# A change to a kernel

A Trainium2 kernel in Tile for eight cores. Each change is traced through the code before it is run; then its result is given, and at the end why.

## The reference

~~~python
import jax, jax.numpy as jnp
from jax import lax
import numpy as np
D_MODEL = 1024
BATCH = 1
SEQ = 512
DEPTH = 1
CHUNK = 64
PLE_DIM = 256
HEAD_DIM = 64
SWA_HEADS = 8
SWA_KV_HEADS = 2
SWA_GROUP = SWA_HEADS // SWA_KV_HEADS
WINDOW = 128
SWA_BLOCK = WINDOW
FOX_HEADS = 8
FOX_BLOCK = 128
D_FF = 4 * D_MODEL
N_BRANCH = 2
RMS_EPS = 1e-6
SWA_Q = SWA_HEADS * HEAD_DIM
SWA_KV = SWA_KV_HEADS * HEAD_DIM
FOX_W = FOX_HEADS * HEAD_DIM
GATE_W = N_BRANCH * D_MODEL
SPLIT_POINTS = tuple(np.cumsum([SWA_Q, SWA_KV, SWA_KV, FOX_W, FOX_W, FOX_W, FOX_HEADS]).tolist())
D_IN = SPLIT_POINTS[-1] + GATE_W
kernel_name = "hybrid_swa_sink_fox_gated_block"
def alibi_slopes(n_heads):
    return jnp.asarray(np.array([2.0 ** (-8.0 * (h + 1) / n_heads) for h in range(n_heads)], dtype=np.float32))
def rms_norm(x, g):
    x32 = x.astype(jnp.float32)
    y = x32 * lax.rsqrt(jnp.mean(jnp.square(x32), axis=-1, keepdims=True) + RMS_EPS)
    return (y * g.astype(jnp.float32)).astype(x.dtype)
def sliding_window_attention(q, k, v, sinks):
    B, S = q.shape[0], q.shape[1]
    nb = S // SWA_BLOCK
    SB = SWA_BLOCK
    qb = q.reshape(B, nb, SB, SWA_KV_HEADS, SWA_GROUP, HEAD_DIM)
    kb = k.reshape(B, nb, SB, SWA_KV_HEADS, HEAD_DIM)
    vb = v.reshape(B, nb, SB, SWA_KV_HEADS, HEAD_DIM)
    def band(t):
        prev = jnp.pad(t[:, :-1], ((0, 0), (1, 0), (0, 0), (0, 0), (0, 0)))
        return jnp.concatenate([prev, t], axis=2)
    k_band, v_band = band(kb), band(vb)
    s = jnp.einsum('bnqkgd,bnskd->bnkgqs', qb, k_band).astype(jnp.float32) * (HEAD_DIM ** -0.5)
    qi = jnp.arange(SB)[:, None] + SB
    si = jnp.arange(2 * SB)[None, :]
    chunk_diff = qi // CHUNK - si // CHUNK
    band_ok = (chunk_diff >= 0) & (chunk_diff <= WINDOW // CHUNK)
    real_key = (jnp.arange(nb)[:, None, None] > 0) | (si >= SB)[None]
    mask = band_ok[None] & real_key
    slopes = alibi_slopes(SWA_HEADS).reshape(SWA_KV_HEADS, SWA_GROUP)
    alibi = -slopes[:, :, None, None] * jnp.abs(qi - si).astype(jnp.float32)
    s = jnp.where(mask[None, :, None, None], s + alibi[None, None], -jnp.inf)
    sink = jnp.broadcast_to(sinks.astype(jnp.float32).reshape(SWA_KV_HEADS, SWA_GROUP)[None, None, :, :, None, None],
                            s.shape[:-1] + (1,))
    probs = jax.nn.softmax(jnp.concatenate([s, sink], axis=-1), axis=-1)[..., :-1]
    out = jnp.einsum('bnkgqs,bnskd->bnqkgd', probs.astype(v.dtype), v_band)
    return out.reshape(B, S, SWA_Q)
def forgetting_attention(q, k, v, f_logit):
    B, S = q.shape[0], q.shape[1]
    nb = S // FOX_BLOCK
    log_f = jax.nn.log_sigmoid(f_logit.astype(jnp.float32))
    c = jnp.cumsum(log_f, axis=1)
    c_k = c.transpose(0, 2, 1)
    kh = k.transpose(0, 2, 1, 3)
    vh = v.transpose(0, 2, 1, 3)
    q_blocks = q.reshape(B, nb, FOX_BLOCK, FOX_HEADS, HEAD_DIM).transpose(1, 0, 3, 2, 4)
    c_blocks = c.reshape(B, nb, FOX_BLOCK, FOX_HEADS).transpose(1, 0, 3, 2)
    k_pos = jnp.arange(S)
    scale = HEAD_DIM ** -0.5
    def one_block(args):
        qb, cq, n = args
        s = jnp.einsum('bhqd,bhsd->bhqs', qb, kh).astype(jnp.float32) * scale
        s = s + cq[..., None] - c_k[:, :, None, :]
        q_pos = n * FOX_BLOCK + jnp.arange(FOX_BLOCK)
        s = jnp.where((k_pos[None, :] <= q_pos[:, None])[None, None], s, -jnp.inf)
        probs = jax.nn.softmax(s, axis=-1)
        return jnp.einsum('bhqs,bhsd->bhqd', probs.astype(vh.dtype), vh)
    out = lax.map(one_block, (q_blocks, c_blocks, jnp.arange(nb, dtype=jnp.int32)))
    return out.transpose(1, 0, 3, 2, 4).reshape(B, S, FOX_W)
def setup_float32(seed: int = 0) -> dict:
    key = jax.random.key(0)
    ks = jax.random.split(key, 18)
    def dense(k, fan_in, fan_out):
        return jax.random.normal(k, (DEPTH, fan_in, fan_out), jnp.float32) * fan_in ** -0.5
    def gain(k, shape):
        return 1.0 + 0.02 * jax.random.normal(k, shape, jnp.float32)
    return {
        "x": jax.random.normal(ks[0], (BATCH, SEQ, D_MODEL), jnp.float32),
        "p": jax.random.normal(ks[1], (DEPTH, BATCH, SEQ, PLE_DIM), jnp.float32),
        "g_mix": gain(ks[2], (DEPTH, D_MODEL)),
        "w_in": dense(ks[3], D_MODEL, D_IN),
        "b_forget": 3.0 + 0.5 * jax.random.normal(ks[4], (DEPTH, FOX_HEADS), jnp.float32),
        "swa_sinks": 0.5 * jax.random.normal(ks[5], (DEPTH, SWA_HEADS), jnp.float32),
        "w_br_swa": dense(ks[6], SWA_Q, D_MODEL),
        "w_br_fox": dense(ks[7], FOX_W, D_MODEL),
        "w_mix_out": dense(ks[8], D_MODEL, D_MODEL),
        "g_mlp": gain(ks[9], (DEPTH, D_MODEL)),
        "w_ff1": dense(ks[10], D_MODEL, D_FF),
        "w_ff2": dense(ks[11], D_FF, D_MODEL),
        "g_ple": gain(ks[12], (DEPTH, D_MODEL)),
        "w_ple_gate": dense(ks[13], D_MODEL, D_MODEL),
        "w_ple_proj": dense(ks[14], PLE_DIM, D_MODEL),
        "g_final": gain(ks[15], (D_MODEL,)),
    }
def reference_float32(x, p, g_mix, w_in, b_forget, swa_sinks, w_br_swa, w_br_fox, w_mix_out,
              g_mlp, w_ff1, w_ff2, g_ple, w_ple_gate, w_ple_proj, g_final):
    B, S = x.shape[0], x.shape[1]
    h = x
    for i in range(DEPTH):
        u = rms_norm(h, g_mix[i])
        z = u @ w_in[i]
        q_a, k_a, v_a, q_b, k_b, v_b, f_b, gate_logits = jnp.split(z, SPLIT_POINTS, axis=-1)
        y_a = sliding_window_attention(
            q_a.reshape(B, S, SWA_HEADS, HEAD_DIM),
            k_a.reshape(B, S, SWA_KV_HEADS, HEAD_DIM),
            v_a.reshape(B, S, SWA_KV_HEADS, HEAD_DIM),
            swa_sinks[i]) @ w_br_swa[i]
        y_b = forgetting_attention(
            q_b.reshape(B, S, FOX_HEADS, HEAD_DIM),
            k_b.reshape(B, S, FOX_HEADS, HEAD_DIM),
            v_b.reshape(B, S, FOX_HEADS, HEAD_DIM),
            f_b + b_forget[i]) @ w_br_fox[i]
        gates = jax.nn.sigmoid(gate_logits).reshape(B, S, N_BRANCH, D_MODEL)
        mixed = gates[:, :, 0] * y_a + gates[:, :, 1] * y_b
        h = h + mixed @ w_mix_out[i]
        u = rms_norm(h, g_mlp[i])
        h = h + jnp.square(jax.nn.relu(u @ w_ff1[i])) @ w_ff2[i]
        ple_gate = jax.nn.sigmoid(rms_norm(h, g_ple[i]) @ w_ple_gate[i])
        h = h + ple_gate * (p[i] @ w_ple_proj[i])
    return rms_norm(h, g_final)
_drawn_inputs = setup_float32
def setup_float32(seed=0):
    import zlib
    import numpy as np
    out = dict(_drawn_inputs(seed))
    spreads = {}
    factors = {'g_mix': 7.913,
     'swa_sinks': 8.0,
     'g_mlp': 9.432,
     'g_ple': 200.0,
     'g_final': 23.847,
     'p': 8.0,
     'w_ple_gate': 8.0,
     'w_ple_proj': 8.0}
    for name, (base, spread) in spreads.items():
        noise = np.random.default_rng([zlib.crc32(name.encode()), seed]).standard_normal(out[name].shape)
        drawn = base * np.exp(spread * noise) if base else spread * noise
        out[name] = __import__('jax').numpy.asarray(drawn.astype(out[name].dtype))
    for name, factor in factors.items():
        out[name] = (out[name] * factor).astype(out[name].dtype)
    return out
def setup_inputs():
    return {k: jnp.asarray(v).astype(jnp.bfloat16) for k, v in setup_float32(0).items()}
def reference(**inputs):
    out = reference_float32(**{k: v.astype(jnp.float32) for k, v in inputs.items()})
    return jax.tree.map(lambda v: v.astype(jnp.bfloat16), out)
~~~

## The kernel

This version passes the check below.

~~~python
import concourse.bass as bass
from concourse import mybir
from concourse.libnrt import PhysicalAddress, get_dma_mask_from_physical, logical_to_physical_core_id
from concourse.masks import make_identity
BF = mybir.dt.bfloat16
F16 = mybir.dt.float16
F32 = mybir.dt.float32
AF = mybir.ActivationFunctionType
ALU = mybir.AluOpType
AX = mybir.AxisListType
ET = mybir.EngineType
ALL8 = ("core_a", "core_b", "hbm")
GROUPS = [list(range(8))]
EPS = 1e-6
NEG = -1e30
LNEXP = "natural_log_exp_and_others"
SIGM = "sigmoid_and_others"
def input_shard_spec():
    return {
        "p": (None, None, ALL8, None),
        "x": (None, ALL8, None),
        "b_forget": (None, ALL8),
        "swa_sinks": (None, ALL8),
        "w_ff1": (None, None, ALL8),
        "w_ff2": (None, ALL8, None),
    }
def kernel(tc, ins, outs):
    nc = tc.nc
    with (
        tc.sbuf_pool(name="sb", bufs=1) as sb,
        tc.sbuf_pool(name="wk", bufs=3) as wk,
        tc.psum_pool(name="ps", bufs=1) as pp,
        tc.manual_schedule(engines={ET.PE, ET.Activation, ET.DVE, ET.SP}),
    ):
        body(tc, nc, ins, outs[0], sb, wk, pp)
def body(tc, nc, ins, out, sb, wk, pp):
    V, S, G, T, D = nc.vector, nc.scalar, nc.gpsimd, nc.tensor, nc.sync
    def psA(name, dt=F32, shape=(128, 512)):
        return pp.tile(list(shape), dt, name=name, tag="A", bufs=4)
    def psB(name, dt=F32, shape=(128, 512)):
        return pp.tile(list(shape), dt, name=name, tag="B", bufs=2)
    def psC(name, dt=F32, shape=(128, 512)):
        return pp.tile(list(shape), dt, name=name, tag="C", bufs=2)
    def after(later, earlier):
        tc.add_manual_dep(later.ins, earlier.ins.name,
                          mybir.DependencyInfo(mybir.DependencyClass.Sync, mybir.DependencyReason.DATA),
                          reason="order of loads")
        return later
    S.preload_act_table_set(LNEXP)
    xo = sb.tile([64, 1024], BF, name="xo")
    S.dma_start(out=xo[:], in_=ins["x"][0])
    w_in = ins["w_in"][0].rearrange("(k p) n -> p k n", p=128)
    wf8 = sb.tile([128, 8, 8], BF, name="wf8")
    S.dma_start(out=wf8[:], in_=w_in[:, :, 2304:2312])
    graw = sb.tile([8, 4, 128], BF, name="graw")
    gnames = ("g_mix", "g_mlp", "g_ple", "g_final")
    def load_g(i):
        src = ins[gnames[i]][:] if i == 3 else ins[gnames[i]][0]
        return (S if i < 2 else D).dma_start(out=graw[:, i, :], in_=src.rearrange("(k p) -> k p", p=128))
    load_g(0)
    load_g(1)
    bfo = sb.tile([128, 1], BF, name="bfo")
    wbr = sb.tile([128, 8, 1024], BF, name="wbr", tag="big16")
    def load_br(h):
        D.dma_start(out=wbr[0:64, h:h + 2, :], in_=ins["w_br_swa"][0, h * 64:(h + 2) * 64].rearrange("(h d) n -> d h n", d=64))
        D.dma_start(out=wbr[64:128, h:h + 2, :], in_=ins["w_br_fox"][0, h * 64:(h + 2) * 64].rearrange("(h d) n -> d h n", d=64))
    pid = D.partition_id()
    QA, QB, KA, KB = (sb.tile([128, 512], F16, name=nm) for nm in ("QA", "QB", "KA", "KB"))
    sph = sb.tile([128, 4, 128], F16, name="sph")
    vz = sb.tile([128, 4, 3, 64], F16, name="vz")
    sinkc = sb.tile([128, 1], BF, name="sinkc")
    wq = sb.tile([128, 8, 128], BF, name="wq")
    wkk = sb.tile([128, 8, 128], BF, name="wkk")
    wv = sb.tile([128, 8, 128], BF, name="wv")
    wf = sb.tile([128, 8, 1], BF, name="wf")
    wg = sb.tile([128, 8, 256], BF, name="wg")
    kv = (pid // 4) * 64
    D.dma_start(out=wq[:, :, 0:64], in_=w_in[:, :, bass.ds(pid * 64, 64)])
    D.dma_start(out=wq[:, :, 64:128], in_=w_in[:, :, bass.ds(pid * 64 + 768, 64)])
    D.dma_start(out=wkk[:, :, 0:64], in_=w_in[:, :, bass.ds(kv + 512, 64)])
    D.dma_start(out=wkk[:, :, 64:128], in_=w_in[:, :, bass.ds(pid * 64 + 1280, 64)])
    zero = sb.tile([128, 512], BF, name="zero")
    V.memset(zero[:], 0.0)
    slopes = sb.tile([128, 8], F32, name="slopes")
    for h in range(8):
        V.memset(slopes[:, h:h + 1], 2.0 ** (-(h + 1)))
    islopes = sb.tile([128, 8], F32, name="islopes")
    for h in range(8):
        V.memset(islopes[:, h:h + 1], 2.0 ** (h + 1))
    pid_s = S.partition_id()
    myslope = sb.tile([128, 1], F32, name="myslope")
    onesb = sb.tile([128, 128], BF, name="onesb")
    V.memset(onesb[:], 1.0)
    eps = sb.tile([128, 1], F32, name="eps")
    V.memset(eps[:], EPS)
    ramp = sb.tile([128, 32], BF, name="ramp")
    V.tensor_tensor_scan(ramp[:], onesb[:, 0:32], zero[:, 0:32], 0.0, op0=ALU.add, op1=ALU.add)
    rampT = sb.tile([128, 32], BF, name="rampT")
    V.transpose(rampT[:], ramp[:])
    idb = sb.tile([128, 128], BF, name="idb")
    V.memset(idb[:], 0.0)
    for i in range(4):
        r = slice(32 * i, 32 * i + 32)
        V.tensor_tensor(idb[r, r], ramp[r, :], rampT[r, :], op=ALU.is_equal)
    def warm(n, w=512, ps=None):
        t = (ps or psB)("warm")
        for _ in range(n):
            T.matmul(t[:, 0:w], zero[:, 0:128], zero[:, 0:w], start=True, stop=True)
    warm(40, 64)
    xops = [psA("xops", BF, (128, 4, 64)) for _ in range(2)]
    for k in range(8):
        T.transpose(xops[k // 4][:, k % 4, :], xo[:, k * 128:(k + 1) * 128], idb[0:64, 0:64])
    gps = psC("gps", BF, (128, 4, 8))
    gT = sb.tile([128, 32], F32, name="gT")
    T.transpose(gps[:, 0, :], graw[:, 0, :], idb[0:8, 0:8])
    V.tensor_copy(gT[:, 0:8], gps[:, 0, :])
    def gB(i, k0, k1, w=64):
        return gT[:, 8 * i + k0:8 * i + k1].unsqueeze(2).to_broadcast([128, k1 - k0, w])
    def rstd_tail(sp, nm):
        ln = sb.tile([128, 64], F32, name="ln" + nm)
        S.activation(ln[:], sp[:], AF.Ln, bias=eps[:], scale=1.0 / 1024)
        r = sb.tile([128, 64], F32, name="r" + nm)
        S.activation(r[:], ln[:], AF.Exp, scale=-0.5)
        return r
    def stat_mm(sp, sq, k0, k1):
        for k in range(k0, k1):
            T.matmul(sp[:], onesb[:], sq[:, k, :], start=k == 0, stop=k == 7)
    H = ((0, 4), (4, 8))
    UA = ((0, 1), (1, 2), (2, 4), (4, 6), (6, 8))
    PIECES = ((0, 1), (1, 3), (3, 8))
    def norm_mul(nm, hg, r, pieces):
        u = []
        for i, (a, b) in enumerate(pieces):
            t = sb.tile([128, b - a, 64], F16, name=f"{nm}{i}")
            last = V.tensor_tensor(t[:], hg[:, a:b, :], r[:].unsqueeze(1).to_broadcast([128, b - a, 64]), op=ALU.mult)
            u.append(t)
        return u, last
    def gather_u(u, nm, tag, pieces):
        res = []
        for i, (a, b) in enumerate(pieces):
            t = sb.tile([128, b - a, 8, 64], F16, name=f"{nm}{i}", tag=f"{tag}{i}")
            with tc.collective(replica_groups=GROUPS, shared_outs=[t[:]], sems=1, stream=f"{nm}{i}") as cc:
                (recv,) = cc.sems
                inc = cc.remote_dma_broadcast_einops(t[:], u[i][:], remote_sem=recv, repeat="R p k f -> S p k R f")
                cc.wait_inc(recv, inc, acquire=[t[:]])
            res += [t[:, k] for k in range(b - a)]
        return res
    sq1 = sb.tile([128, 8, 64], BF, name="sq1")
    xg = sb.tile([128, 8, 64], F32, name="xg")
    ssp1 = psC("ssp1", F32, (128, 64))
    for i, (a, b) in enumerate(H):
        S.activation(sq1[:, a:b], xops[i][:], AF.Square)
        V.tensor_tensor(xg[:, a:b], xops[i][:], gB(0, a, b), op=ALU.mult)
        warm(1 if i else 3, 128)
        stat_mm(ssp1, sq1, a, b)
    r1 = rstd_tail(ssp1, "1")
    S.copy(myslope[:], slopes[:, bass.ds(pid_s, 1)])
    myislope = sb.tile([128, 1], F32, name="myislope")
    S.copy(myislope[:], islopes[:, bass.ds(pid_s, 1)])
    S.copy(wf[:], wf8[:, :, bass.ds(pid_s, 1)])
    xT = sb.tile([128, 8, 64], BF, name="xT")
    for i, (a, b) in enumerate(H):
        S.copy(xT[:, a:b], xops[i][:])
    u1, last_u1 = norm_mul("u1", xg, r1, UA)
    warm(18, 128)
    T.transpose(gps[:, 1, :], graw[:, 1, :], idb[0:8, 0:8])
    warm(2, 128)
    V.tensor_copy(gT[:, 8:16], gps[:, 1, :])
    ua = gather_u(u1, "ua", "ua", UA)
    def load_w(t, ap, k0, k1, dep=None, cs=slice(None)):
        r = ap.rearrange("(k p) n -> p k n", p=128)
        i = D.dma_start(out=t[:, k0:k1, cs], in_=r[:, k0:k1, cs])
        if dep is not None:
            after(i, dep)
    after(D.dma_start(out=bfo[:], in_=ins["b_forget"][:, :].to_broadcast([128, 1])), last_u1)
    (D.dma_start(out=wv[:, :, 0:64], in_=w_in[:, :, bass.ds(kv + 640, 64)]))
    D.dma_start(out=wv[:, :, 64:128], in_=w_in[:, :, bass.ds(pid * 64 + 1792, 64)])
    D.dma_start(out=sinkc[:], in_=ins["swa_sinks"][:, :].to_broadcast([128, 1]))
    for i in range(2):
        D.dma_start(out=wg[:, i * 4:i * 4 + 4, :], in_=w_in[:, i * 4:i * 4 + 4, bass.ds(pid * 256 + 2312, 256)])
    for i in range(2, 4):
        load_g(i)
    po = sb.tile([64, 256], BF, name="po")
    for h in range(0, 8, 2):
        load_br(h)
    wmix = sb.tile([128, 8, 1024], BF, name="wmix")
    for k in range(4):
        load_w(wmix, ins["w_mix_out"][0], k, k + 1)
    load_w(wmix, ins["w_mix_out"][0], 4, 5, cs=slice(0, 256))
    tri = sb.tile([128, 512], F16, name="tri")
    G.memset(tri[:], 1.0)
    G.affine_select(out=tri[:], in_=tri[:], compare_op=ALU.is_ge, fill=0.0, base=0,
                    pattern=[[1, 512]], channel_multiplier=-1)
    cmask = sb.tile([128, 128], BF, name="cmask")
    G.memset(cmask[:], 0.0)
    G.affine_select(out=cmask[:], in_=cmask[:], compare_op=ALU.is_ge, fill=NEG, base=0,
                    pattern=[[-1, 128]], channel_multiplier=1)
    dist = sb.tile([128, 256], F32, name="dist")
    G.iota(dist[:], [[-1, 256]], base=128, channel_multiplier=1, allow_small_or_imprecise_dtypes=True)
    idh = sb.tile([128, 128], F16, name="idh")
    V.tensor_copy(idh[:], idb[:])
    idq = sb.tile([128, 128], F16, name="idq")
    V.tensor_scalar(idq[:], idb[:], 1.0 / 256, None, op0=ALU.mult)
    dmask = sb.tile([128, 257], BF, name="dmask")
    V.scalar_tensor_tensor(dmask[:, 0:256], dist[:], -1.0, dist[:], op0=ALU.mult, op1=ALU.min)
    V.memset(dmask[0:64, 192:256], NEG)
    V.memset(dmask[64:128, 0:64], NEG)
    dslope = sb.tile([128, 128], BF, name="dslope")
    V.tensor_scalar(dslope[:], idb[:], myslope[:], None, op0=ALU.mult)
    losel = sb.tile([64, 1], F32, name="losel")
    V.memset(losel[:], 0.0)
    V.memset(losel[0:2, :], -1.0)
    V.memset(losel[0:1, :], 0.0)
    V.memset(sph[:], 0.0)
    G.memset(QB[0:64, :], 0.0)
    G.memset(QB[0:3, :], 1.0)
    G.memset(QA[64:128, :], 0.0)
    G.memset(KA[64:128, :], 0.0)
    G.memset(vz[:, :, 1, :], 0.0)
    LAND = ((1, 2), (2, 3), (3, 5), (5, 7), (7, 8))
    land = [sb.tile([64, b - a, 1024], BF, name=f"land{a}") for a, b in LAND]
    for t in land:
        G.memset(t[:], 0.0)
    qp = psA("qp")
    kp = psA("kp")
    def qk_mm(w, p, k0, k1):
        for k in range(k0, k1):
            T.matmul(p[:], w[:, k, :], ua[k], start=k == 0, stop=k == 7)
    def f_mm():
        for t in range(4):
            for k in range(8):
                T.matmul(fps[:, t:t + 1], ua[k][:, 2 * t:2 * t + 2, :], wf[:, k, :], start=k == 0, stop=k == 7)
    vps = {}
    def v_mm(i):
        p = psB("vps", F32, (128, 2, 128))
        for t in range(2):
            for k in range(8):
                T.matmul(p[:, t, :], ua[k][:, 4 * i + 2 * t:4 * i + 2 * t + 2, :], wv[:, k, :], start=k == 0, stop=k == 7)
        vps[i] = p
    def evac_half(eng, t, p, r, sc=1.0):
        r = slice(64 * r, 64 * r + 64)
        if eng is S:
            S.activation(t[r, :], p[r, :], AF.Copy, scale=sc)
        else:
            V.tensor_scalar(t[r, :], p[r, :], sc, None, op0=ALU.mult)
    fps = psC("fps", F32, (128, 4))
    lf, na, sp = (sb.tile([128, 4], F32, name=nm) for nm in ("lf", "na", "sp"))
    def sp_in():
        V.tensor_scalar(lf[:], fps[:], bfo[:], None, op0=ALU.add)
        V.scalar_tensor_tensor(na[:], lf[:], -1.0, lf[:], op0=ALU.mult, op1=ALU.min)
    def sp_act():
        S.activation(na[:], na[:], AF.Exp)
        S.activation(na[:], na[:], AF.Ln, bias=1.0)
    def sp_hi():
        V.scalar_tensor_tensor(sp[:], lf[:], 0.0, na[:], op0=ALU.min, op1=ALU.subtract)
        V.tensor_scalar(sph[:, :, 0:2], sp[:].unsqueeze(2).to_broadcast([128, 4, 2]), -1.0, None, op0=ALU.mult)
        V.scalar_tensor_tensor(sph[:, :, 2], sp[:], -1.0, sph[:, :, 0], op0=ALU.mult, op1=ALU.subtract)
    def v_out(eng, i):
        (S.copy if eng is S else V.tensor_copy)(vz[:, 2 * i:2 * i + 2, 0:3:2, :],
                                                vps[i][:].rearrange("p t (h d) -> p t h d", h=2))
    cps = psC("cps")
    chi = sb.tile([64, 512], F16, name="chi")
    def dec_mm():
        for t in range(4):
            T.matmul(cps[:, t * 128:512], sph[:, t, :], tri[:, 0:512 - t * 128], start=t == 0, stop=t == 3)
    def c_hi():
        S.copy(chi[:], cps[0:64, :])
    def c_lo():
        V.scalar_tensor_tensor(KB[0:64, :], chi[:], losel[:], cps[0:64, :], op0=ALU.mult, op1=ALU.add)
    oTs = []
    def oT_init(i):
        t = psC("oT")
        T.matmul(t[:, 256 * i:256 * i + 256], zero[:, 0:128], zero[:, 0:256], start=True, stop=False, skip_group_check=True)
        oTs.append(t)
    oS = sb.tile([128, 512], F16, name="oS")
    gsend = sb.tile([128, 2, 512], F16, name="gsend")
    class Unit:
        def __init__(self, half, n):
            self.half, self.n = half, n
            self.kb0 = (n - 1 if n else 0) if half == 0 else 0
            self.nk = n + 1 - self.kb0
            self.w = self.nk * 128
        def scores(self):
            qs = slice(self.n * 128, (self.n + 1) * 128)
            ks = slice(self.kb0 * 128, (self.n + 1) * 128)
            w = self.w
            s = self.s = psA("s")
            if self.half == 0:
                T.matmul(s[:, 0:w + 1], dslope[:], dmask[:, 256 - w:257], start=True, stop=False)
                T.matmul(s[:, 0:w], QA[:, qs], KA[:, ks], start=False, stop=True)
                self.we = w + 1
            else:
                T.matmul(s[:, 0:w], QB[:, qs], KB[:, ks], start=True, stop=False)
                T.matmul(s[:, w - 128:w], idb[:], cmask[:], start=False, stop=True)
                self.we = w
        def rmax(self):
            self.nm = wk.tile([128, 1], F32, name="nm", bufs=6)
            V.tensor_reduce(self.nm[:], self.s[:, 0:self.we], axis=AX.X, op=ALU.max, negate=True)
        def exp(self):
            self.P = wk.tile([128, 513], F16, name="P", bufs=6)
            self.rs = wk.tile([128, 1], F32, name="rs", bufs=6)
            S.activation(self.P[:, 0:self.we], self.s[:, 0:self.we], AF.Exp, bias=self.nm[:], accum_out=self.rs[:])
        def recip(self):
            self.rc = wk.tile([128, 1], F32, name="rc", bufs=8)
            V.reciprocal(self.rc[:], self.rs[:])
        def diag(self, eng):
            self.dr = wk.tile([128, 128], F16, name="dr", bufs=8)
            eng.tensor_scalar(self.dr[:], idh[:], self.rc[:], None, op0=ALU.mult)
        def trans(self):
            self.pt = psB("pt")
            for j in range(self.nk):
                T.matmul(self.pt[:, j * 128:(j + 1) * 128], self.P[:, j * 128:(j + 1) * 128], self.dr[:], start=True, stop=True)
        def evac(self, eng):
            self.PT = wk.tile([128, 512], F16, name="PT", bufs=8)
            (S.copy if eng is S else V.tensor_copy)(self.PT[:, 0:self.w], self.pt[:, 0:self.w])
        def pv(self):
            h, n = self.half, self.n
            for j in range(self.nk):
                T.matmul(oTs[n // 2][:, n * 128:(n + 1) * 128], vz[:, self.kb0 + j, h:h + 2, :],
                         self.PT[:, j * 128:(j + 1) * 128], start=False, stop=False, skip_group_check=True)
    gall = sb.tile([128, 2, 8, 64], F16, name="gall")
    def gate_act(b, gp):
        r = S.activation(gsend[:, b, :], gp[:], AF.Sigmoid)
        dst = gall[:, b]
        with tc.collective(replica_groups=GROUPS, shared_outs=[dst], sems=1, stream=f"g{b}") as cc:
            (recv,) = cc.sems
            inc = cc.remote_dma_broadcast_einops(dst, gsend[:, b, :], remote_sem=recv, rearrange="R p (S f) -> S p R f")
            cc.wait_inc(recv, inc, acquire=[dst])
        return r
    A = [Unit(0, n) for n in range(4)]
    B = [Unit(1, n) for n in range(4)]
    oT_init(0)
    gp = [None, None]
    def gate_part(b, k0, k1):
        if gp[b] is None:
            gp[b] = psA("gp")
        for k in range(k0, k1):
            T.matmul(gp[b][:], wg[:, k, b * 128:(b + 1) * 128], ua[k], start=k == 0, stop=k == 7)
    qk_mm(wq, qp, 0, 1)
    qk_mm(wkk, kp, 0, 1)
    qk_mm(wq, qp, 1, 2)
    qk_mm(wkk, kp, 1, 2)
    qk_mm(wq, qp, 2, 4)
    qk_mm(wkk, kp, 2, 4)
    qk_mm(wkk, kp, 4, 6)
    qk_mm(wq, qp, 4, 6)
    f_mm()
    qk_mm(wq, qp, 6, 8)
    sp_in()
    qk_mm(wkk, kp, 6, 8)
    sp_act()
    evac_half(S, QB, qp, 1, 0.125)
    v_mm(0)
    sp_hi()
    V.tensor_scalar(dmask[:, 256:257], sinkc[:], myislope[:], None, op0=ALU.mult)
    evac_half(S, KA, kp, 0)
    evac_half(S, QA, qp, 0, 0.125)
    dec_mm()
    v_out(V, 0)
    evac_half(S, KB, kp, 1)
    A[0].scores()
    A[3].scores()
    c_hi()
    A[0].rmax()
    A[2].scores()
    A[3].rmax()
    A[1].scores()
    A[0].exp()
    v_mm(1)
    c_lo()
    A[3].exp()
    A[2].rmax()
    B[1].scores()
    A[3].recip()
    A[1].rmax()
    A[2].exp()
    B[3].scores()
    A[3].diag(G)
    v_out(V, 1)
    oT_init(1)
    A[1].exp()
    B[1].rmax()
    gate_part(1, 0, 2)
    A[2].recip()
    B[3].rmax()
    B[1].exp()
    A[2].diag(G)
    A[3].trans()
    B[2].scores()
    A[3].evac(S)
    gate_part(1, 2, 4)
    A[1].recip()
    B[1].recip()
    B[2].rmax()
    B[3].exp()
    A[1].diag(G)
    A[2].trans()
    gate_part(0, 0, 2)
    A[0].recip()
    B[1].diag(V)
    A[0].diag(G)
    B[2].exp()
    A[2].evac(V)
    B[1].trans()
    B[0].scores()
    B[3].recip()
    A[1].trans()
    B[1].evac(S)
    B[3].diag(G)
    gate_part(1, 4, 6)
    B[0].rmax()
    A[1].evac(S)
    B[2].recip()
    B[2].diag(V)
    B[0].exp()
    A[0].trans()
    B[1].pv()
    B[3].trans()
    A[0].evac(S)
    B[0].recip()
    A[2].pv()
    S.preload_act_table_set(SIGM)
    A[1].pv()
    B[3].evac(V)
    B[0].diag(G)
    B[2].trans()
    gate_part(1, 6, 8)
    B[2].evac(V)
    B[0].trans()
    B[3].pv()
    B[0].evac(V)
    A[3].pv()
    B[2].pv()
    last_g = gate_act(1, gp[1])
    B[0].pv()
    A[0].pv()
    gate_part(0, 2, 4)
    last_o = V.tensor_copy(oS[:, 256:512], oTs[1][:, 256:512])
    last_o = S.copy(oS[:, 0:256], oTs[0][:, 0:256])
    oall = sb.tile([128, 8, 64], F16, name="oall")
    with tc.collective(replica_groups=GROUPS, shared_outs=[oall[:]], sems=1, stream="o") as cc:
        (recv,) = cc.sems
        inc = cc.remote_dma_broadcast_einops(oall[:], oS[:], remote_sem=recv, rearrange="R p (S f) -> S p R f")
        cc.wait_inc(recv, inc, acquire=[oall[:]])
    gate_part(0, 4, 6)
    gate_part(0, 6, 8)
    last_g = gate_act(0, gp[0])
    S.preload_act_table_set(LNEXP)
    load_w(wmix, ins["w_mix_out"][0], 4, 6, last_o, slice(256, 1024))
    load_w(wmix, ins["w_mix_out"][0], 6, 7, last_g)
    load_w(wmix, ins["w_mix_out"][0], 5, 6, cs=slice(0, 256))
    load_w(wmix, ins["w_mix_out"][0], 7, 8)
    D.dma_start(out=po[:], in_=ins["p"][0, 0])
    HM = ((0, 2), (2, 5), (5, 8))
    mp = []
    def mp_init(i):
        a, b = HM[i]
        p = (psA if i == 2 else psB)("mp", F32, (128, b - a, 64))
        T.matmul(p[:], idb[:], xT[:, a:b, :], start=True, stop=False, skip_group_check=True)
        mp.append(p)
    mp_init(0)
    t1 = sb.tile([128, 8, 64], F16, name="t1")
    t2 = sb.tile([128, 8, 64], F16, name="t2")
    mixed = sb.tile([128, 8, 64], F16, name="mixed")
    for a, b in H:
        ya = psA("ya", F32, (128, 4, 64))
        yb = psA("yb", F32, (128, 4, 64))
        for m in range(a, b):
            ms = slice(m * 128, (m + 1) * 128)
            for h in range(8):
                T.matmul(ya[:, m - a, :], wbr[0:64, h, ms], oall[0:64, h, :], start=h == 0, stop=h == 7)
                T.matmul(yb[:, m - a, :], wbr[64:128, h, ms], oall[64:128, h, :], start=h == 0, stop=h == 7)
        def by_core(t):
            return t.rearrange("p (r b) f -> p r b f", b=2)
        gv = gall[:].rearrange("p b r f -> p r b f")
        for e in (slice(1, 2), slice(0, 1)) if a == 0 else (slice(0, 2),):
            for t, y, c in ((t1, ya, 0), (t2, yb, 4)):
                V.tensor_tensor(by_core(t[:, a:b])[:, :, e], by_core(y[:])[:, :, e],
                                gv[:, c + a // 2:c + b // 2, e], op=ALU.mult)
        V.tensor_tensor(mixed[:, a:b], t1[:, a:b], t2[:, a:b], op=ALU.add)
    mp_init(1)
    mp_init(2)
    def proj64(p, w, src, k0, k1, m0=0, m1=8):
        for m in range(m0, m1):
            for k in range(k0, k1):
                T.matmul(p[:, m - m0, :], w[:, k, m * 128:(m + 1) * 128], src[:, k, :], start=k == k0, stop=k == k1 - 1)
    w1 = sb.tile([128, 8, 512], BF, name="w1")
    for k in range(0, 8, 2):
        load_w(w1, ins["w_ff1"][0], k, k + 2, last_g if k == 0 else None)
    def mix_mm(i, k0, k1):
        a, b = HM[i]
        for m in range(a, b):
            for k in range(k0, k1):
                T.matmul(mp[i][:, m - a, :], wmix[:, k, m * 128:(m + 1) * 128], mixed[:, k, :], start=False, stop=False,
                         skip_group_check=True)
    h1 = sb.tile([128, 8, 64], F16, name="h1")
    hg1 = sb.tile([128, 8, 64], F32, name="hg1")
    sq2 = sb.tile([128, 8, 64], BF, name="sq2")
    ssp2 = psC("ssp2", F32, (128, 64))
    for k0, k1 in ((0, 4), (4, 6), (6, 7), (7, 8)):
        for i in (1, 2, 0) if k0 == 4 else range(3):
            mix_mm(i, k0, k1)
    pops = psC("pops", BF, (128, 2, 72))
    for i in range(2):
        T.transpose(pops[:, i, 64:72], graw[:, 2 + i, :], idb[0:8, 0:8])
    for k in range(2):
        T.transpose(pops[:, k, 0:64], po[:, k * 128:(k + 1) * 128], idb[0:64, 0:64])
    a, b = HM[0]
    V.tensor_copy(h1[:, a:b], mp[0][:])
    V.tensor_tensor(sq2[:, a:b], h1[:, a:b], h1[:, a:b], op=ALU.mult)
    for i in (1, 2):
        a, b = HM[i]
        S.activation(sq2[:, a:b], mp[i][:], AF.Square)
    for i in range(3):
        a, b = HM[i]
        V.tensor_tensor(hg1[:, a:b], mp[i][:], gB(1, a, b), op=ALU.mult)
    feats = [k for i in (1, 0, 2) for k in range(*HM[i])]
    warm(1, 128, ps=psA)
    for k in feats:
        T.matmul(ssp2[:], onesb[:], sq2[:, k, :], start=k == feats[0], stop=k == feats[-1])
    warm(8, ps=psA)
    r2 = rstd_tail(ssp2, "2")
    u2, last_u2 = norm_mul("u2", hg1, r2, PIECES)
    for i in (1, 2):
        a, b = HM[i]
        S.copy(h1[:, a:b], mp[i][:])
    V.tensor_copy(gT[:, 16:32].rearrange("p (i k) -> p i k", i=2), pops[:, :, 64:72])
    poT = sb.tile([128, 2, 64], BF, name="poT")
    V.tensor_copy(poT[:], pops[:, :, 0:64])
    ub = gather_u(u2, "ub", "ub", PIECES)
    w2 = sb.tile([128, 4, 1024], BF, name="w2")
    for k in range(4):
        load_w(w2, ins["w_ff2"][0], k, k + 1, last_u2 if k == 0 else None)
    wproj = sb.tile([128, 2, 1024], BF, name="wproj")
    load_w(wproj, ins["w_ple_proj"][0], 0, 2)
    wple = sb.tile([128, 8, 1024], BF, name="wple", tag="big16")
    for k in range(8):
        load_w(wple, ins["w_ple_gate"][0], k, k + 1)
    aT = sb.tile([128, 4, 512], F16, name="aT")
    fp = [psA("fp") for _ in range(4)]
    for k0, k1 in PIECES[:-1]:
        for m in range(4):
            for k in range(k0, k1):
                T.matmul(fp[m][:], w1[:, k, m * 128:(m + 1) * 128], ub[k], start=k == 0, stop=False)
    for m in range(4):
        for k in range(PIECES[-1][0], 8):
            T.matmul(fp[m][:], w1[:, k, m * 128:(m + 1) * 128], ub[k], start=False, stop=k == 7)
        rl = wk.tile([128, 512], F16, name="rl")
        S.activation(rl[:], fp[m][:], AF.Relu, scale=1.0 / 16)
        V.tensor_tensor(aT[:, m, :], rl[:], rl[:], op=ALU.mult)
    CH = [(0, 2), (2, 4), (4, 6), (6, 7), (7, 8)]
    recvs = []
    h2 = sb.tile([128, 8, 64], F16, name="h2")
    hg2 = sb.tile([128, 8, 64], F32, name="hg2")
    sq3 = sb.tile([128, 8, 64], BF, name="sq3")
    ssp3 = psC("ssp3", F32, (128, 64))
    def ff2_mm(dp, m, k0, k1, t0=0, t1=512):
        for k in range(k0, k1):
            T.matmul(dp[:], w2[:, k, m * 128:(m + 1) * 128], aT[:, k, t0:t1], start=k == 0, stop=k == 3)
    def ff2_chunk(c):
        a, b = CH[c]
        n = b - a
        ds_ = wk.tile([128, n, 512], F16, name=f"ds{n}", bufs=3 if n == 2 else 2)
        if c == 4:
            for f, t0, t1 in ((V.tensor_copy, 0, 256), (V.tensor_copy, 256, 384), (S.copy, 384, 512)):
                dp = psA("dp", F32, (128, t1 - t0))
                ff2_mm(dp, a, 0, 4, t0, t1)
                f(ds_[:, 0, t0:t1], dp[:])
        elif c == 0:
            dps = [psA("dp") for _ in range(2)]
            for k0, k1 in ((0, 3), (3, 4)):
                for m in range(2):
                    ff2_mm(dps[m], m, k0, k1)
            V.tensor_copy(ds_[:, 0, :], dps[0][:])
            S.copy(ds_[:, 1, :], dps[1][:])
        else:
            for m in range(a, b):
                dp = psA("dp")
                ff2_mm(dp, m, 0, 4)
                if m % 2 or m == 6:
                    S.copy(ds_[:, m - a, :], dp[:])
                else:
                    V.tensor_copy(ds_[:, m - a, :], dp[:])
        dr_ = wk.tile([128, 8, n, 64], F16, name=f"drr{n}", bufs=3 if n == 2 else 2)
        with tc.collective(replica_groups=GROUPS, shared_outs=[dr_[:]], sems=1, stream=f"d{c}") as cc:
            (recv,) = cc.sems
            inc = cc.remote_dma_broadcast_einops(dr_[:], ds_[:], remote_sem=recv, rearrange="R p m (S f) -> S p R m f")
            cc.wait_inc(recv, inc, acquire=[dr_[:]])
        recvs.append(dr_)
    def sum_chunk_dve(c):
        a, b = CH[c]
        src = recvs[c]
        n = 8
        while n > 2:
            n //= 2
            t = wk.tile([128, n, b - a, 64], F16, name=f"tree{n}", bufs=1)
            V.tensor_tensor(t[:], src[:, 0:n], src[:, n:2 * n], op=ALU.add)
            src = t
        s1 = wk.tile([128, b - a, 64], F32, name="tree1", bufs=1)
        V.tensor_tensor(s1[:], src[:, 0], src[:, 1], op=ALU.add)
        V.scalar_tensor_tensor(h2[:, a:b, :], s1[:], 256.0, h1[:, a:b, :], op0=ALU.mult, op1=ALU.add)
        S.activation(sq3[:, a:b], h2[:, a:b], AF.Square)
    def sum_chunk(c):
        a, b = CH[c]
        sp2 = psB("sp2", F32, (128, b - a, 64))
        if c == 4:
            T.matmul(sp2[:], idq[:], h1[:, a:b, :], start=True, stop=False)
        for r in range(8):
            T.matmul(sp2[:], idh[:], recvs[c][:, r, :, :], start=r == 0 and c < 4, stop=r == 7)
        if c == 4:
            S.activation(sq3[:, a:b], sp2[:], AF.Square, scale=256.0)
            V.tensor_scalar(h2[:, a:b, :], sp2[:], 256.0, None, op0=ALU.mult)
            return
        V.scalar_tensor_tensor(h2[:, a:b, :], sp2[:], 256.0, h1[:, a:b, :], op0=ALU.mult, op1=ALU.add)
        S.activation(sq3[:, a:b], h2[:, a:b], AF.Square)
    for c in range(5):
        ff2_chunk(c)
        if c == 2:
            sum_chunk_dve(0)
    for c in range(1, 4):
        sum_chunk(c)
    V.tensor_tensor(hg2[:, 0:4], h2[:, 0:4], gB(2, 0, 4), op=ALU.mult)
    sum_chunk(4)
    V.tensor_tensor(hg2[:, 4:8], h2[:, 4:8], gB(2, 4, 8), op=ALU.mult)
    stat_mm(ssp3, sq3, 0, 7)
    warm(1)
    stat_mm(ssp3, sq3, 7, 8)
    pjp = psC("pjp", F32, (128, 8, 64))
    for m in range(8):
        for k in range(2):
            T.matmul(pjp[:, m, :], wproj[:, k, m * 128:(m + 1) * 128], poT[:, k, :], start=k == 0, stop=k == 1)
    pj = sb.tile([128, 8, 64], F16, name="pj")
    warm(2)
    r3 = rstd_tail(ssp3, "3")
    S.preload_act_table_set(SIGM)
    u3 = sb.tile([128, 8, 64], F16, name="u3")
    for a, b in ((0, 2), (2, 4), (4, 8)):
        V.tensor_tensor(u3[:, a:b], hg2[:, a:b], r3[:].unsqueeze(1).to_broadcast([128, b - a, 64]), op=ALU.mult)
    V.tensor_copy(pj[:], pjp[:])
    th3 = sb.tile([128, 8, 64], F16, name="th3")
    ad = sb.tile([128, 8, 64], F16, name="ad")
    h3 = sb.tile([128, 8, 64], F16, name="h3")
    hg3 = sb.tile([128, 8, 64], BF, name="hg3")
    sq4 = sb.tile([128, 8, 64], BF, name="sq4")
    ssp4 = psC("ssp4", F32, (64, 1))
    PARTS = ((0, 3), (3, 6), (6, 8))
    lps = []
    for a, b in PARTS:
        lp = psA("lp", F32, (128, b - a, 64))
        if a == 0:
            T.matmul(lp[:], zero[:, 0:128], zero[:, 0:(b - a) * 64], start=True, stop=False, skip_group_check=True)
            for k in range(8):
                for m in range(a, b):
                    T.matmul(lp[:, m - a, :], wple[:, k, m * 128:(m + 1) * 128], u3[:, k, :], start=False, stop=False,
                             skip_group_check=True)
        else:
            proj64(lp, wple, u3, 0, 8, a, b)
        lps.append(lp)
    KS = 5
    ops = [psB("op", BF, (64, KS * 128)), psB("op", BF, (64, (8 - KS) * 128))]
    def th(i):
        a, b = PARTS[i]
        S.activation(th3[:, a:b], lps[i][:], AF.Sigmoid)
    def ad_(i):
        a, b = PARTS[i]
        V.tensor_tensor(ad[:, a:b], th3[:, a:b], pj[:, a:b], op=ALU.mult)
    def h3_(i):
        a, b = PARTS[i]
        V.tensor_tensor(h3[:, a:b], ad[:, a:b], h2[:, a:b], op=ALU.add)
    def hg_(eng, i):
        a, b = PARTS[i]
        eng.tensor_tensor(hg3[:, a:b], h3[:, a:b], gB(3, a, b), op=ALU.mult)
    def sq_(eng, i):
        a, b = PARTS[i]
        if eng is S:
            S.activation(sq4[:, a:b], h3[:, a:b], AF.Square)
        else:
            eng.tensor_tensor(sq4[:, a:b], h3[:, a:b], h3[:, a:b], op=ALU.mult)
    th(0)
    ad_(0)
    h3_(0)
    th(1)
    hg_(G, 0)
    sq_(S, 0)
    ad_(1)
    th(2)
    h3_(1)
    S.preload_act_table_set(LNEXP)
    hg_(G, 1)
    ad_(2)
    sq_(V, 1)
    h3_(2)
    sq_(V, 2)
    hg_(V, 2)
    def op_(k):
        t, o = ops[k // KS], k % KS * 128
        T.transpose(t[:, o:o + 128], hg3[:, k, :], idb[:])
    for a, b in ((0, 3), (3, 8)):
        for k in range(a, b):
            T.matmul(ssp4[:], sq4[:, k, :], onesb[:, 0:1], start=k == 0, stop=k == 7)
        if a == 0:
            warm(1)
        for k in range(a, b):
            op_(k)
    r4 = sb.tile([64, 1], F32, name="r4")
    ln4 = sb.tile([64, 1], F32, name="ln4")
    S.activation(ln4[:], ssp4[:], AF.Ln, bias=eps[0:64], scale=1.0 / 1024)
    S.activation(r4[:], ln4[:], AF.Exp, scale=-0.5)
    ob = sb.tile([64, 1024], BF, name="ob")
    S.activation(ob[:, KS * 128:], ops[1][:], AF.Copy, scale=r4[:])
    V.tensor_scalar(ob[:, 0:KS * 128], ops[0][:], r4[:], None, op0=ALU.mult)
    D.dma_start(out=out[0, 0:64], in_=ob[:])
    with tc.collective(replica_groups=GROUPS, shared_outs=[t[:] for t in land], sems=5, stream="z") as cc:
        for arm in tc.SwitchCoreId([ET.Pool], n=256):
            rank = arm.logical % 8
            def phys(r):
                return logical_to_physical_core_id(arm.logical - rank + r, arm.node_id_4)
            to = PhysicalAddress.from_phys(phys(0), node_id=arm.node_id_4)
            for i, (a, b) in enumerate(LAND):
                if a <= rank < b:
                    cc.remote_dma(land[i][:, rank - a, :], ob[:], remote_sem=cc.sems[i], pid=to.pnc, routing_id=to.rid,
                                  dma_engine_mask=get_dma_mask_from_physical(arm.pa.phys, to.phys))
            if rank == 0:
                cc.wait_entry_barrier(synchronizes=[t[:] for t in land])
                for i, (a, b) in enumerate(LAND):
                    n = sum(get_dma_mask_from_physical(phys(r), to.phys).bit_count() for r in range(a, b))
                    cc.wait_inc(cc.sems[i], n, acquire=[land[i][:]])
    for i, (a, b) in enumerate(LAND):
        (D if i % 2 else S).dma_start(out=out[0, a * 64:b * 64].rearrange("(r p) f -> p r f", p=64), in_=land[i][:])
~~~

## The check

Each version is built for the chip and then run in the instruction-level simulator with its race detector on. The run must end, and the outputs must be finite and agree with the reference within bounds. A version can fail by a data race, a semaphore race, a deadlock, NaN or inf, wrong values, a read of memory that it has not written, or a refusal by the build. The simulator fills memory that was never written with NaN and refuses most reads of bytes that still belong to an earlier tile. Tile gives a tile its slot at its first write; tiles of one tag take their slots in the order in which the code first writes them, while other ready work may be reordered; a deadlock over slots is found when the kernel is built.

## Change 1, to the kernel above

~~~diff
--- before.py
+++ after.py
@@ -551,7 +551,7 @@
     CH = [(0, 2), (2, 4), (4, 6), (6, 7), (7, 8)]
     recvs = []
     h2 = sb.tile([128, 8, 64], F16, name="h2")
-    hg2 = sb.tile([128, 8, 64], F32, name="hg2")
+    hg2 = sb.tile([128, 8, 64], F16, name="hg2")
     sq3 = sb.tile([128, 8, 64], BF, name="sq3")
     ssp3 = psC("ssp3", F32, (128, 64))
     def ff2_mm(dp, m, k0, k1, t0=0, t1=512):
@@ -608,6 +608,7 @@
         for r in range(8):
             T.matmul(sp2[:], idh[:], recvs[c][:, r, :, :], start=r == 0 and c < 4, stop=r == 7)
         if c == 4:
+            V.scalar_tensor_tensor(hg2[:, a:b], sp2[:], 256.0, gB(2, a, b), op0=ALU.mult, op1=ALU.mult)
             S.activation(sq3[:, a:b], sp2[:], AF.Square, scale=256.0)
             V.tensor_scalar(h2[:, a:b, :], sp2[:], 256.0, None, op0=ALU.mult)
             return
@@ -617,50 +618,53 @@
         ff2_chunk(c)
         if c == 2:
             sum_chunk_dve(0)
-    for c in range(1, 4):
-        sum_chunk(c)
-    V.tensor_tensor(hg2[:, 0:4], h2[:, 0:4], gB(2, 0, 4), op=ALU.mult)
-    sum_chunk(4)
-    V.tensor_tensor(hg2[:, 4:8], h2[:, 4:8], gB(2, 4, 8), op=ALU.mult)
-    stat_mm(ssp3, sq3, 0, 7)
-    warm(1)
-    stat_mm(ssp3, sq3, 7, 8)
     pjp = psC("pjp", F32, (128, 8, 64))
     for m in range(8):
         for k in range(2):
             T.matmul(pjp[:, m, :], wproj[:, k, m * 128:(m + 1) * 128], poT[:, k, :], start=k == 0, stop=k == 1)
     pj = sb.tile([128, 8, 64], F16, name="pj")
-    warm(2)
+    S.copy(pj[:], pjp[:])
+    PARTS = ((0, 3), (3, 6), (6, 8))
+    lps = []
+    for a, b in PARTS:
+        lp = psA("lp", F32, (128, b - a, 64))
+        T.matmul(lp[:], zero[:, 0:128], zero[:, 0:(b - a) * 64], start=True, stop=False, skip_group_check=True)
+        lps.append(lp)
+    def lp_mm(i, k0, k1):
+        a, b = PARTS[i]
+        for k in range(k0, k1):
+            for m in range(a, b):
+                T.matmul(lps[i][:, m - a, :], wple[:, k, m * 128:(m + 1) * 128], hg2[:, k, :], start=False, stop=False,
+                         skip_group_check=True)
+    def hg2_(a, b):
+        V.tensor_tensor(hg2[:, a:b], h2[:, a:b], gB(2, a, b), op=ALU.mult)
+    sum_chunk(1)
+    hg2_(0, 4)
+    sum_chunk(2)
+    sum_chunk(3)
+    hg2_(4, 7)
+    lp_mm(0, 0, 4)
+    sum_chunk(4)
+    lp_mm(1, 0, 4)
+    stat_mm(ssp3, sq3, 0, 8)
+    lp_mm(2, 0, 4)
+    for i in range(3):
+        lp_mm(i, 4, 8)
     r3 = rstd_tail(ssp3, "3")
     S.preload_act_table_set(SIGM)
-    u3 = sb.tile([128, 8, 64], F16, name="u3")
-    for a, b in ((0, 2), (2, 4), (4, 8)):
-        V.tensor_tensor(u3[:, a:b], hg2[:, a:b], r3[:].unsqueeze(1).to_broadcast([128, b - a, 64]), op=ALU.mult)
-    V.tensor_copy(pj[:], pjp[:])
+    zg = sb.tile([128, 8, 64], F32, name="zg")
     th3 = sb.tile([128, 8, 64], F16, name="th3")
     ad = sb.tile([128, 8, 64], F16, name="ad")
     h3 = sb.tile([128, 8, 64], F16, name="h3")
     hg3 = sb.tile([128, 8, 64], BF, name="hg3")
     sq4 = sb.tile([128, 8, 64], BF, name="sq4")
     ssp4 = psC("ssp4", F32, (64, 1))
-    PARTS = ((0, 3), (3, 6), (6, 8))
-    lps = []
-    for a, b in PARTS:
-        lp = psA("lp", F32, (128, b - a, 64))
-        if a == 0:
-            T.matmul(lp[:], zero[:, 0:128], zero[:, 0:(b - a) * 64], start=True, stop=False, skip_group_check=True)
-            for k in range(8):
-                for m in range(a, b):
-                    T.matmul(lp[:, m - a, :], wple[:, k, m * 128:(m + 1) * 128], u3[:, k, :], start=False, stop=False,
-                             skip_group_check=True)
-        else:
-            proj64(lp, wple, u3, 0, 8, a, b)
-        lps.append(lp)
     KS = 5
     ops = [psB("op", BF, (64, KS * 128)), psB("op", BF, (64, (8 - KS) * 128))]
     def th(i):
         a, b = PARTS[i]
-        S.activation(th3[:, a:b], lps[i][:], AF.Sigmoid)
+        V.tensor_tensor(zg[:, a:b], lps[i][:], r3[:].unsqueeze(1).to_broadcast([128, b - a, 64]), op=ALU.mult)
+        S.activation(th3[:, a:b], zg[:, a:b], AF.Sigmoid)
     def ad_(i):
         a, b = PARTS[i]
         V.tensor_tensor(ad[:, a:b], th3[:, a:b], pj[:, a:b], op=ALU.mult)
@@ -677,13 +681,13 @@
         else:
             eng.tensor_tensor(sq4[:, a:b], h3[:, a:b], h3[:, a:b], op=ALU.mult)
     th(0)
+    th(1)
     ad_(0)
     h3_(0)
-    th(1)
+    th(2)
     hg_(G, 0)
     sq_(S, 0)
     ad_(1)
-    th(2)
     h3_(1)
     S.preload_act_table_set(LNEXP)
     hg_(G, 1)
~~~

### Trace

1. The diff, hunk by hunk.
 - `hg2` goes from F32 to F16, [128, 8, 64].
 - In `sum_chunk(4)`, a new V op writes `hg2[:, 7:8]` from `sp2` (tag B) and `gT`.
 - `pjp` (tag C) moves before the chunk sums, and its copy to `pj` moves from V to S. Three `lp` tiles (tag A) get zero matmuls early. `lp_mm` takes `hg2` as moving operand in place of `u3`. `hg2_` covers 0..4 and 4..7. The `warm` calls before `ssp3` and `r3` go.
 - `u3` goes and `zg` (F32) comes. The old `PARTS`/`lps` block goes. `th` multiplies by `r3` on V and then takes the sigmoid.
 - `th(1)` and `th(2)` move earlier.

2. Coverage of `hg2`. `CH` is (0,2), (2,4), (4,6), (6,7), (7,8).
 - `sum_chunk_dve(0)` writes `h2[:, 0:2]` and `sum_chunk(1)` writes 2:4; `hg2_(0, 4)` follows both on V.
 - Chunks 2 and 3 write 4:6 and 6:7; `hg2_(4, 7)` follows.
 - Chunk 4 writes column 7 through the new op.
 - `lp_mm(0, 0, 4)` reads k = 0..3; every k from 4 to 7 is read after `sum_chunk(4)`. Each read has an earlier writer in the code, and Tile adds the waits.

3. Algebra of the new op. For c == 4, `sp2` is `idq` (1/256) times `h1` plus the eight received parts, so it is h2/256. The op multiplies by 256.0 and then by the gain, giving h2·g, the same quantity as `hg2_`. One input is PSUM and the other SBUF (`gT`), so the limit of one PSUM tensor input on VectorE is kept. The shapes are both [128, 1, 64].

4. Tag A, four slots: can the three `lp` tiles block? The four `dp` tiles ahead of them are one of chunk 3 and three of chunk 4. Their readers are V and S copies placed earlier in the code, which need only PE work also placed earlier. No later A tile is needed to free them, and nothing takes A after `lp`. The chain closes without a cycle.

5. Tag C, two slots. The first writes now come as `pjp`, `ssp3`, `ssp4`. `pjp` follows `ssp2` and `pops`: `ssp2` is read by `rstd_tail(ssp2, "2")`, and `pops` by the copies to `gT` and `poT`, all earlier. `ssp4` needs a slot that `S.copy(pj[:], pjp[:])` or the Ln on `ssp3` frees, both placed ahead of it on S. The early `ssp3 = psC(...)` call takes no slot.

6. Tag B, two slots. `sp2` for chunks 1 to 4 is freed by reads on V and S directly after each. Chunk 4 has three readers, two on V and one on S, and Tile serializes same-bank accesses by two engines. Then `warm`, `ops[0]` and `ops[1]` are first written in the old order, well after chunk 4.

7. PE order against V: `lp_mm(0, 0, 4)` stands before the chunk 4 matmuls and waits for `hg2_(0, 4)`. That V op needs only chunks 0 and 1. The receive of chunk 4 does not depend on `lp_mm`: its sends come from `ff2_chunk(4)`, already issued. No cycle results.

8. PSUM accumulation in `lp`. Each tile's zero matmul has `start=True` over its own columns, for example 3·64 = 192 fp32 in one bank. All later matmuls use `start=False`, so the bits stay set and they add. The three tiles occupy separate banks. Moving 64 columns of F16 against BF weights is the dtype pair that `u3` had.

9. Space: `u3` (1024 B) goes, `hg2` loses 1024 B and `zg` adds 2048 B per partition. The net is zero.

10. `th`: V reads one PSUM operand and `r3`, and writes F32 `zg`. S reads `zg` with Sigmoid after `preload_act_table_set(SIGM)`. All three `th` precede the LNEXP preload. `(h2·g) @ W · r3` equals `(h2·g·r3) @ W` because `r3` depends only on the token in the free dimension. In exact arithmetic this is sound.

11. Range: does h2·g fit F16, now that `r3` comes after the rounding? The F16 maximum is 65504. `g_ple` is about 200 (`'g_ple': 200.0` times 1 ± 0.02). So |h2| must stay under about 327.
 - `g_mlp` is about 9.43, so the normalised input has rms 9.43. `w_ff1` has variance 1/1024, so the pre-activation z has standard deviation about 9.43.
 - The mean of relu(z)^4 is 1.5·9.43^4 ≈ 11900, with root about 109.
 - `w_ff2` has variance 1/4096 over 4096 terms, so the MLP addition has standard deviation about 109. The `1.0 / 16` on Relu with the 256.0 later agrees with large values here.
 - So h2 has standard deviation about 109, and h2·g about 21800.

12. The limit of 327 is about 3 standard deviations. The two-sided tail there is about 0.27 %. Over 512·1024 = 524288 elements that is about 1400, or roughly 2 or 3 in every token's 1024 features. `h2` itself in F16 is safe (five standard deviations is 545). The old `hg2` was F32, and the old `u3` was scaled by `r3` ≈ 1/109, giving about 200 in standard deviation, up to about 1000. That scaling is now missing at the F16 write.

13. Consequence: the V writes to `hg2` in `hg2_(0, 4)` round values above 65504 to F16 infinity. The Trainium skill's VectorE page says that compute is FP32 internal; it does not say how an F16 output overflows, so IEEE infinity is the natural expectation. In `lp_mm` an infinity times weights of either sign gives ±inf, and a token with several of them gives inf − inf = NaN in `lp`. Sigmoid then carries NaN to `th3`, `h3` and the output.

14. Forecast: slots, waits, operands and coverage all hold in steps 2 to 10. The F16 `hg2` overflows on any schedule, since it depends only on values, and the first sign should be an infinity in `hg2`. A saturating conversion would instead leave finite clipped values, which is the lesser possibility.

Verdict before the run: it produces NaN or inf (chance of passing: 6 in 100).

### Result

The version produced NaN or inf.

~~~text
concourse.bass_interp.WorkerFailure: Worker process crashed during simulation: 1 (exit code 1), 2 (exit code 1), 3 (exit code 1), 4 (exit code 1), 6 (exit code 1), 7 (exit code 1)
Worker 1 raised bass_rust.NonfiniteError: hg2_1052 has 18 nonfinite elements, 0.2197265625%
(The other workers' errors are in this exception's `raised`, and on stderr.)
~~~

## Trying a fix

Steps 11 to 13 found it. Worker 1's `hg2_1052` is the F16 `hg2`; 18 nonfinite elements at 0.2197265625% mean 8192 checked, one 128 by 64 feature block, near step 12's 0.27 %. The repair stores h2·g/256 and restores 256 in F32 `zg`.

~~~diff
--- before.py
+++ after.py
@@ -609,5 +609,5 @@
             T.matmul(sp2[:], idh[:], recvs[c][:, r, :, :], start=r == 0 and c < 4, stop=r == 7)
         if c == 4:
-            V.scalar_tensor_tensor(hg2[:, a:b], sp2[:], 256.0, gB(2, a, b), op0=ALU.mult, op1=ALU.mult)
+            V.tensor_tensor(hg2[:, a:b], sp2[:], gB(2, a, b), op=ALU.mult)
             S.activation(sq3[:, a:b], sp2[:], AF.Square, scale=256.0)
             V.tensor_scalar(h2[:, a:b, :], sp2[:], 256.0, None, op0=ALU.mult)
@@ -638,5 +638,5 @@
                          skip_group_check=True)
     def hg2_(a, b):
-        V.tensor_tensor(hg2[:, a:b], h2[:, a:b], gB(2, a, b), op=ALU.mult)
+        V.scalar_tensor_tensor(hg2[:, a:b], h2[:, a:b], 1.0 / 256, gB(2, a, b), op0=ALU.mult, op1=ALU.mult)
     sum_chunk(1)
     hg2_(0, 4)
@@ -664,5 +664,5 @@
     def th(i):
         a, b = PARTS[i]
-        V.tensor_tensor(zg[:, a:b], lps[i][:], r3[:].unsqueeze(1).to_broadcast([128, b - a, 64]), op=ALU.mult)
+        V.scalar_tensor_tensor(zg[:, a:b], lps[i][:], 256.0, r3[:].unsqueeze(1).to_broadcast([128, b - a, 64]), op0=ALU.mult, op1=ALU.mult)
         S.activation(th3[:, a:b], zg[:, a:b], AF.Sigmoid)
     def ad_(i):
~~~

At 1/256, `hg2` has a standard deviation near 85, far below 65504. `sp2` already holds h2/256, so all eight columns share one scale, and `zg` multiplies it back in F32. Relative rounding stays that of `u3`. No tile, slot or byte is added. The remaining risk is a fault after `lp_mm` that the crash hid, such as an order or a bound on the values; it looks small. Chance of passing: 87 in 100.

The patched version passed the check.

The run confirms that with 1/256 in both writes and 256.0 in `zg` the version passes; the patched version was not run on a chip. The patch cures the fault and adds no wait. It keeps the F16 `hg2` and the early `lp_mm`. It gives up a little at the low end, where h2·g below about 1/64 becomes subnormal in F16. The three hunks are one scale and were tested only together.

## Why change 1 failed

The deciding rule is the range of F16, applied to the values that the code draws: a factor that bounds a tile has to act before the tile is rounded to F16, or a constant has to stand in for it. Before the change `hg2` was F32, and `u3` was rounded to F16 only after the multiplication by `r3`. On a chip, a non-finite `hg2` would reach the logits through the unmasked matmul as well (not run).

The trace in hindsight. The forecast was right, and steps 11 and 12 decided it. Step 6 is false in "freed by reads on V and S directly after each": for chunks 1 to 3 only V reads `sp2`, since `S.activation` there reads `h2`; only chunk 4 adds an S reader. The slot conclusion holds. Steps 13 and 14 rested on a guess about conversion at overflow; the result settles it for the simulator, which gives non-finite values rather than clipping, and leaves the chip open. The patched version keeps the reordering of steps 2 to 8, so those waits and slots raised no report there.

To carry over. When a change moves a normalising factor past a matmul and narrows the intermediate to F16, bound the unnormalised value (here gain times residual) against 65504, using the scales of the drawn inputs.
